# A change to a kernel

A Trainium2 kernel in Tile. Each change is traced through the code before it is run; then its result is given, and at the end why.

## The inputs

From the reference program:

~~~python
D_MODEL = 1024
BATCH = 1
SEQ = 512
DEPTH = 2
DEC_BATCH = 1
DEC_SEQ = 64
PAST_LEN = 1024
CHUNK = 64
EPS = 1e-6
GLA_HEADS = 4
GLA_KEY_DIM = D_MODEL // 2
GLA_VALUE_DIM = D_MODEL
GLA_DK = GLA_KEY_DIM // GLA_HEADS
GLA_DV = GLA_VALUE_DIM // GLA_HEADS
GLA_GATE_RANK = 16
GLA_GATE_NORM = 16.0
SSD_INNER = 2 * D_MODEL
SSD_HEADDIM = 64
SSD_HEADS = SSD_INNER // SSD_HEADDIM
SSD_GROUPS = 4
SSD_DSTATE = 128
CONV_WIDTH = 4
SSD_CONV_DIM = SSD_INNER + 2 * SSD_GROUPS * SSD_DSTATE
N_BRANCH = 2
IN_SPLITS = (GLA_KEY_DIM, GLA_KEY_DIM, GLA_VALUE_DIM, GLA_VALUE_DIM, GLA_GATE_RANK,
             SSD_INNER, SSD_CONV_DIM, SSD_HEADS, N_BRANCH * D_MODEL)
D_IN_PROJ = sum(IN_SPLITS)
PEER_HEADS = 8
PEER_NKEYS = 128
PEER_EXPERTS = PEER_NKEYS * PEER_NKEYS
PEER_DQ = 256
PEER_TOPK = 16
PEER_TOKEN_BLOCK = 128
kernel_name = "hybrid_gla_ssd_peer_streaming_step"
~~~

The reference program's inputs, by name, type and shape:

~~~text
x_prompt: float32 [1, 512, 1024]
x_sample: float32 [1, 64, 1024]
state_gla: float32 [2, 1, 4, 128, 256]
state_ssd: float32 [2, 1, 32, 64, 128]
state_conv: float32 [2, 1, 3, 3072]
c_prompt: float32 [1, 1024]
c_sample: float32 [1, 1024]
w_ada: float32 [2, 1024, 6144]
b_ada: float32 [2, 6144]
norm1_w: float32 [2, 1024]
w_in: float32 [2, 1024, 10288]
gla_gk_w2: float32 [2, 16, 512]
gla_gk_b: float32 [2, 512]
gla_norm_w: float32 [2, 256]
gla_proj: float32 [2, 1024, 1024]
ssd_conv_w: float32 [2, 4, 3072]
ssd_conv_b: float32 [2, 3072]
ssd_dt_bias: float32 [2, 32]
ssd_A_log: float32 [2, 32]
ssd_D: float32 [2, 32]
ssd_norm_w: float32 [2, 2048]
ssd_proj: float32 [2, 2048, 1024]
w_out: float32 [2, 1024, 1024]
norm2_w: float32 [2, 1024]
peer_wq: float32 [2, 1024, 2048]
peer_keys1: float32 [2, 8, 128, 128]
peer_keys2: float32 [2, 8, 128, 128]
peer_u: float32 [2, 16384, 1024]
peer_v: float32 [2, 16384, 1024]
final_norm_w: float32 [1024]
~~~

## The kernel

This version passes the check below. Parts that the changes do not touch are left out, as marked.

~~~python
import math
from contextlib import ExitStack
from itertools import islice
import concourse.bass as bass
import concourse.tile as tile
from concourse import mybir
from concourse._compat import with_exitstack
F32 = mybir.dt.float32
F32R = mybir.dt.float32r
I32 = mybir.dt.int32
U32 = mybir.dt.uint32
AF = mybir.ActivationFunctionType
ALU = mybir.AluOpType
PSUM = bass.MemoryType.PSUM
DRAM = bass.MemoryType.DRAM
P = 128
L = 2
D = 1024
KB = 8
NS = 64
NP = 512
T = NS + NP
HT = T // 2
EPS = 1e-6
TILES = [(0, NS)] + [(NS + P * i, P) for i in range(NP // P)]
NBLK = 128
EB = 128
GX = 32
GR = P // GX
GT = P + GX
TD = T - GT
QTILES = [(T - P, P)] + [(P * i, min(P, T - P - P * i)) for i in range((T - P + P - 1) // P)]
TG = 52
NG = TD // TG
GB = 8
LW = 4
UY = 6 * TD * 0.453e-3
# ... lines 38 to 48 stand in the diff
NC_ = 50
NF1, NF2 = 3, 3
FL, MA, MP = 1, 3, 2
AB = 2
MC = 1
SD = 1
GQ = 16
S1 = 58
R_GD = 0.38
R_GLA = 0.26
R_GN = 0.67
R_N0 = 0.9
R_N1 = 0.4
R_ADA = 0.44
SM = {}
_off = 0
for _n, _w in (("b_ada", 48), ("n1w", 8), ("n2w", 8), ("convw", 96), ("convb", 24), ("gkb", 4),
               ("gnw", 2), ("snw", 16), ("Dc", 16), ("prev", 72), ("fw", 8)):
    SM[_n] = (_off, _off + _w)
    _off += _w
NSM = _off
class Weights:
    def __init__(self, nc, raw, parts, raw_bufs, lead):
        self.nc, self.raw, self.parts = nc, raw, parts
        self.items, self.rt, self.sp = [], {}, {}
        self.nd = self.ns = 0
        self.rb, self.lead = raw_bufs, lead
        self.stop = 1 << 30
        self.dve = set()
        self.extra, self.nl = None, -1
        self.narrow = 1 << 30
    def widen(self, pool):
        self.extra, self.nl = pool, -1
        self.rb = 5 if pool else 3
    def add(self, aps, pool=None, tag="w"):
        for a in aps:
            self.items.append((a, self.parts if pool is None else pool, tag))
        return len(self.items) - len(aps)
    @staticmethod
    def width(a):
        return math.prod(a.shape[1:])
    def _load(self, i):
        a = self.items[i][0]
        self.nl += 1
        src = self.raw if self.extra is None or i >= self.narrow or self.nl % 5 < 3 else self.extra
        r = src.tile([P, self.width(a)], F32, name=f"raw{i}", tag="raw")
        self.nc.sync.dma_start(r if len(a.shape) == 2 else r.rearrange("p (b c) -> p b c", b=a.shape[1]), a)
        self.rt[i] = r
    def _split(self, i):
        a, pool, tag = self.items[i]
        pool = pool if pool is self.parts else pool[0]
        w = self.width(a)
        r = self.rt.pop(i)
# ... lines 102 to 106 left out
    def advance(self, upto):
        while self.ns < min(upto, self.stop, len(self.items)):
            while self.nd <= self.ns:
# ... lines 110 to 113 left out
        while self.nd < min(self.ns + (3 if self.nd >= self.narrow else self.rb), len(self.items)):
            self._load(self.nd)
            self.nd += 1
    def preload(self, upto):
        while self.nd < upto:
            self._load(self.nd)
            self.nd += 1
    def get(self, i):
        self.advance(i + 1 + self.lead)
        return self.sp.pop(i)
class Slots:
    def __init__(self, *tiles):
        self.free = list(tiles)
    def tile(self, shape, dtype, name=None, tag=None):
        return self.free.pop(0)[:, :shape[-1]]
def weave(main, *sides, drain=True):
    st = [[g, r, 0.0, True] for g, r in sides]
    for _ in main:
        for s in st:
            s[2] += s[1]
            while s[3] and s[2] >= 1.0:
                s[2] -= 1.0
                s[3] = next(s[0], None) is not None
# ... lines 137 to 140 left out
def pace(main, side):
    a = b = 0.0
    for t in main:
        a += t
        while b <= a:
            t = next(side, None)
# ... lines 147 to 155 left out
def hybrid_kernel(ctx, tc, A, O):
    nc = tc.nc
    PE, DV, AC, PO = nc.tensor, nc.vector, nc.scalar, nc.gpsimd
    ctx.enter_context(tc.manual_schedule())
    pool = lambda name, bufs=1, **k: ctx.enter_context(tc.tile_pool(name=name, bufs=bufs, **k))
    cst = pool("cst")
    hp = pool("hp")
# ... lines 163 to 167 left out
    def open_pairs(i):
        st = ExitStack()
        pairs[:] = [st, st.enter_context(tc.tile_pool(name=f"pp{i}", bufs=2, space=PSUM))]
# ... lines 171 to 193 left out
    fold = cst.tile([P, GX], F32, name="fold")
# ... lines 195 to 197 left out
    g_dram = [dram.tile([NG, P, (P + 16) * TG], F32, name=f"g_dram{l}") for l in range(L)]
    a_dram = [dram.tile([AH, P, TD], F32, name=f"a_dram{l}") for l in range(L)]
# ... lines 200 to 215 left out
    class SumSq:
# ... lines 217 to 220 left out
        def square(self, blk):
            sq = self.tp.tile([P, T], F32, name=f"{self.name}q{self.i}", tag=self.tag, bufs=self.bufs)
            AC.activation(sq, blk, AF.Square)
            self.pend.append(sq)
        def more(self, blk, eng=PO):
# ... lines 226 to 228 left out
        def block(self, b, blk):
            if b in (0, 6, 7):
                self.square(blk)
            else:
                self.more(blk, DV)
        def mm(self, keep=0):
            while len(self.pend) > keep:
                sq = self.pend.pop(0)
# ... lines 237 to 243 left out
    def modulate(x, r, sc, sh, name, t_, each):
        hi = hp.tile([P, KB, T], F32R, name=name + "hi", tag="hhi")
        lo = hp.tile([P, KB, T], F32R, name=name + "lo", tag="hlo")
# ... lines 247 to 259 left out
    def fan(blocks):
        def step(i, k, xh, xl):
            (hi, lo), mc, ps = blocks[i]
            ws = slice(k * mc, (k + 1) * mc)
            for j, (w, xx) in enumerate(((hi, xh), (hi, xl), (lo, xh))):
# ... lines 265 to 283 left out
    def cond_setup():
        c = cst.tile([P, KB, 2], F32, name="adac")
        nc.scalar.dma_start(c, A["cT"].rearrange("p (k s) -> p k s", s=2))
        for l in range(L):
            s_ = cst.tile([P, NSM], F32, name=f"sm{l}")
            nc.scalar.dma_start(s_, A["small"][l])
            sm.append(s_)
            mods.append(cst.tile([P, 48, 2], F32, name=f"mod{l}"))
# ... lines 292 to 297 left out
        silc.append(cp)
# ... lines 299 to 301 left out
    def ada_gen(tp, chunks, bufs):
# ... lines 303 to 315 left out
        for i, (l, n, kq) in enumerate(todo):
# ... lines 317 to 338 left out
            for c0, nm in ((2, "n1w"), (8, "n2w")):
                if n in (c0, c0 + 1):
                    o = 4 * (n - c0)
# ... lines 342 to 347 left out
    def mixer(l, x, r):
# ... lines 349 to 358 left out
        with tc.tile_pool(name=f"nm{l}", bufs=1) as tp:
            if x is None:
# ... lines 361 to 364 left out
                next(ada)
# ... lines 366 to 373 left out
                r = rstd_of(tp, sums, D, EPS, "x0")
# ... lines 375 to 379 left out
            alts[l][0].append(Slots(*(tp.tile([P, D], F32R, name=f"alt{l}_{i}") for i in range(2 * (NF1 - 2)))))
            W.stop = base + NF1
            pj = []
            for i in range(NF1):
                mc = 64 if i == 0 else P
                ps = pair(f"f{l}_{i}") if i == 2 else [pat(f"f{l}_{i}_{a}") for a in range(2)]
                pj.append((nxt(), mc, ps))
            t_ = tp.tile([P, KB, T], F32, name=f"nt{l}")
            hh, hl = modulate(x, r, sc1, sh1, f"n1_{l}", t_, fan(pj))
# ... lines 389 to 392 left out
        def proj(evac, src=None, nk=KB, mcols=P):
            xh, xl = src or (hh, hl)
            hi, lo = nxt()
            ps = ppt(f"pj{l}_{cur[0]}")
            for k in range(nk):
                ws = slice(k * mcols, (k + 1) * mcols)
                for j, (w, xx) in enumerate(((hi, xh), (hi, xl), (lo, xh))):
# ... lines 400 to 406 left out
        mst = ExitStack()
        bg = mst.enter_context(tc.tile_pool(name=f"bg{l}", bufs=1))
        def big(name, slot):
            return bg.tile([P, KB, T], F32, name=f"{name}{l}", tag=f"big{slot}")
        pfp = mst.enter_context(tc.tile_pool(name=f"pf{l}", bufs=2))
        sst = ExitStack()
        sg = sst.enter_context(tc.tile_pool(name=f"sg{l}", bufs=1))
        wk = sst.enter_context(tc.tile_pool(name=f"wk{l}", bufs=2))
# ... lines 415 to 433 left out
        for c0, n in TILES:
            DV.memset(rst[:, c0:c0 + 1], 0.0)
        att_sb = []
        for i in range(2):
            t_ = sg.tile([P, 4, P], F32, name=f"att{i}")
            PO.memset(t_, 0.0)
            att_sb.append(t_)
# ... lines 441 to 444 left out
        def gd_gen():
# ... lines 446 to 480 left out
            for t, (c0, n) in enumerate(TILES):
                pt = pat(f"dtp{l}_{t}")
                PE.transpose(pt[:n, 0:32], xx[:, c0:c0 + n], ident[o_, 32:64])
                PE.transpose(pt[:n, 32:64], dl[:, c0:c0 + n], ident[o_, 32:64])
# ... lines 485 to 489 left out
            for t, (c0, n) in enumerate(TILES):
# ... lines 491 to 497 left out
        vt = big("v", 1)[:, 0:8, :].rearrange("p k t -> p (k t)")[:, 0:4 * D].rearrange("p (t c) -> p t c", t=4)
        vs = sg.tile([NS, D], F32, name="vs", tag="Ss")
# ... lines 500 to 502 left out
        def v_evac(ps, b):
            f = pfp.tile([P, T], F32, name=f"vf{b}", tag="pf")
            AC.activation(halves(f), ps[:, :, :HT], AF.Copy)
            pend.append((b, f))
        def v_tr():
            while pend:
                b, f = pend.pop()
                pt, pu = pat(f"vp{l}_{b}"), pat(f"vu{l}_{b}")
                PE.transpose(pu[:NS, :P], f[:, 0:NS], ident)
                for t in range(4):
                    c0 = TILES[t + 1][0]
                    PE.transpose(pt[:, t * P:(t + 1) * P], f[:, c0:c0 + P], ident)
                DV.tensor_copy(vt[:, :, b * P:(b + 1) * P], pt.rearrange("p (t c) -> p t c", t=4))
                DV.tensor_copy(vs[:, b * P:(b + 1) * P], pu[:NS, :P])
        def qkv_gen():
# ... lines 518 to 520 left out
            for b in range(8):
                for i, _ in enumerate(proj(lambda ps: v_evac(ps, b))):
# ... lines 523 to 526 left out
        def conv(ps, cb, dst):
# ... lines 528 to 552 left out
            cq.extend([lambda: (tap(0), tap(1)), lambda: tap(2), act, fin])
        cq = []
        def staged(it):
            while True:
                if cq:
                    cq.pop(0)()
                if next(it, None) is None:
# ... lines 560 to 566 left out
        def gla_gen():
# ... lines 568 to 570 left out
            def prep(t):
                c0, n = TILES[t]
                cs = slice(c0, c0 + n)
                bs = bp[:, :, cs]
                mid, last = c0 + n // 2 - 1, c0 + n - 1
                qkt = hp.tile([P, 2, 4, P], F32, name=f"gqk{t}", tag="h2t")
                qik = wk.tile([P, 2, 4, P], F32, name=f"gqi{t}", tag="xw")
                def ex(src, sc, j):
                    e = wk.tile([P, 4, P], F32, name=f"ge{t}_{j}", tag="wt")[:, :, :n]
                    AC.activation(e, src, AF.Exp, scale=sc)
# ... lines 581 to 594 left out
            def scores(t):
# ... lines 596 to 598 left out
                qkt, qik, dec = pr.pop(t)
                at = pat(f"gat{l}_{t}").rearrange("p (h i) -> p h i", h=4)
# ... lines 601 to 615 left out
            for t, (c0, n) in enumerate(TILES):
                scores(t + 1)
                yield 1
                cs = slice(c0, c0 + n)
                zero = t == 1
                asb, kn, qik, dec = at_.pop(t)
                v = vtile(t)
                os_ = []
                for hb in range(2):
# ... lines 625 to 632 left out
                    os_.append(o)
# ... lines 634 to 651 left out
        def gla_norm():
            for h in range(4):
# ... lines 654 to 656 left out
                ss.more(qk[:, 2 * h + 1, :])
# ... lines 658 to 666 left out
        def ssd_gen(hf, xs, bc):
# ... lines 668 to 681 left out
            def mk_ab(t, g):
                if t < len(TILES) and t != 1:
# ... lines 684 to 687 left out
                    abq.append(ab)
            def prep(t):
                c0, n = TILES[t]
                cs = slice(c0, c0 + n)
                xd = hp.tile([P, 16, 64], F32, name=f"xd{t}", tag="h2t")
# ... lines 693 to 718 left out
            for t, (c0, n) in enumerate(TILES):
                cs = slice(c0, c0 + n)
                zero = t == 1
                xd, xw, bt, cbm, mb = pr.pop(t)
# ... lines 723 to 734 left out
                def intra(q, yi):
                    wt = wts.pop(q)
# ... lines 737 to 741 left out
                def inter(g):
                    ab = abq.pop(0)
# ... lines 744 to 816 left out
        gq = gate_gen(qk)
        weave(chain(conv_gen(1, xs1, bc1), islice(gq, GQ)), (ssd_gen(0, xs0, bc0), (31 + SD) / (46 + GQ)),
              (gla_norm(), R_GN))
        weave(chain(gq, gate_gen(xs0)), (ssd_gen(1, xs1, bc1), (31 + SD) / (S1 - GQ)))
        nc.sync.dma_start(O["conv"][l], cvo.rearrange("p a b c -> p (a b c)"))
        sst.close()
        mg = mst.enter_context(tc.tile_pool(name=f"mg{l}", bufs=1))
# ... lines 824 to 833 left out
        def norm_gen(xs, hf):
            for g in range(2):
                ss = SumSq(mg, 1, f"sn{l}_{hf}{g}", "ssq")
                for b in range(4):
                    (ss.more if b else ss.square)(xs[:, 4 * g + b, :])
# ... lines 839 to 851 left out
        if l == 0:
            ada = ada_gen(mg, [(0, n) for n in range(4, 12)] + [(1, n) for n in range(12)], 6)
            next(ada)
            side = [(ada, R_ADA)]
        weave(gate_gen(xs1), (chain(split_gen(oT, qk), norm_gen(xs0, 0)), R_N0))
        def sig_gen(src, out):
            for b in range(8):
# ... lines 859 to 863 left out
                yield from proj(lambda ps: out(b, th[0], ps), src)
# ... lines 865 to 889 left out
        ss = SumSq(mg, 3, f"n2s{l}", "ssq")
        def x_out(ps, b):
            for a, c, s in ((0, slice(0, NS), 0), (0, slice(NS, HT), 1), (1, slice(HT, T), 1)):
                pc = slice(c.start - a * HT, c.stop - a * HT)
                DV.scalar_tensor_tensor(x[:, b, c], ps[:, a, pc], ga1[:, b, s:s + 1], x[:, b, c],
                                        op0=ALU.mult, op1=ALU.add)
            if b >= 6:
                ss.mm()
            ss.block(b, x[:, b, :])
        for b in range(8):
            for _ in proj(lambda ps: x_out(ps, b), mT):
                pass
        nc.scalar.dma_start(xs_dram, x)
        spare = mg.tile([P, KB, T], F32R, name="spare", tag="phi")
        nt = mg.tile([P, KB, T], F32, name="n2t", tag="plo")
        sums = ss.sums()
        for g, _ in side:
            for _ in g:
                pass
        r = rstd_of(mg, sums, D, EPS, f"n2r{l}")
        alts[l][1].append(Slots(*(spare.rearrange("p k t -> p (k t)")[:, i * D:(i + 1) * D]
                               for i in range(2 * (NF2 - 2)))))
        W.stop = cur[0] + NF2
        pq = []
        for i in range(NF2):
            ps = pair(f"fq{l}_{i}") if i < 2 else [pat(f"fq{l}_{i}_{a}") for a in range(2)]
            pq.append((nxt(), P, ps))
        h2 = modulate(x, r, m[:, 32:40, :], m[:, 24:32, :], f"n2_{l}", nt, fan(pq))
        W.stop = 1 << 30
        W.advance(cur[0] + 1)
        mst.close()
        return h2, nxt, [q_[2] for q_ in pq]
    def v_plan():
        sums = [(1, 0, GB // 2)]
        for c in range(0, EB, GB):
            sums += [(0, c, c + GB), (1, c + GB // 2, min(c + GB // 2 + GB, EB))]
        return [(h, c, c == c0, c + 2 == c1) for h, c0, c1 in sums for c in range(c0, c1, 2)]
    def peer(l, h2, nxt, pq):
        hh, hl = h2
        m = mods[l]
        vpl = [None]
        plan = v_plan()
        ub, vb = {}, {}
        for i in range(AH):
            ub[i] = W.add([A["uT"][l, i]])
        for i, (h, c, _, _) in enumerate(plan):
            if AH <= i + LW < EB:
                ub[i + LW] = W.add([A["uT"][l, i + LW]])
            vb[i] = W.add([A["v"][l, c:c + 2, :, h * QF * P:(h + 1) * QF * P].rearrange("b e c -> e b c")],
                          *((vpl, "v") if i >= VF else ()))
            if VF < i < EB - LW and i % 4 < (2 if AH <= i + LW else 1):
                W.dve.add(vb[i])
# ... lines 942 to 947 stand in the diff
        gidx = hp.tile([P, P], I32, name=f"gidx{l}", tag="gidx")
        gw = hp.tile([P, P], F32, name=f"gw{l}", tag="gw")
        gidx2 = hp.tile([P, GX], I32, name=f"gidx2{l}", tag="gidx2")
        gw2 = hp.tile([P, GX], F32, name=f"gw2{l}", tag="gw2")
        def u_mm(b):
            hi, lo = W.get(ub[b])
            ps = pat(f"u{l}_{b}")
            ups[b] = ps
            for k in range(KB):
                ws = slice(k * P, (k + 1) * P)
                for j, (w, x) in enumerate(((hi, hh), (hi, hl), (lo, hh))):
                    PE.matmul(ps[:, :TD], w[:, ws], x[:, k, :TD], start=k == 0 and j == 0, stop=k == KB - 1 and j == 2)
                if k % 2 == 1 and k < KB - 1:
                    yield UY
        ups = {}
        def u_gen(b):
            yield from u_mm(b)
            ps = ups.pop(b)
            a = up.tile([P, TD], F32, name=f"ag{b}", tag="ag", bufs=3)
            AC.activation(a, ps[:, :TD], AF.Gelu)
            nc.scalar.dma_start(a_dram[l][b], a)
            yield UY
        def tokens(parts):
            for k in range(KB):
# ... lines 972 to 989 stand in the diff
                    steps.append((lambda j=j: begin(j), lambda j=j: use(j, gts.pop(j))))
            def then(*fs):
                steps.extend((None, f) for f in fs)
            def dot(a):
                return lambda j, g: DV.scalar_tensor_tensor(g, g, 1.0, hold, op0=ALU.mult, op1=ALU.mult,
                                                            accum_out=a[:, j:j + 1])
            def vadd(w):
                def use(j, g):
                    if j == 0:
                        DV.tensor_scalar(hold, g, w[:, 0:1], None, op0=ALU.mult)
                    else:
                        DV.scalar_tensor_tensor(hold, g, w[:, j:j + 1], hold, op0=ALU.mult, op1=ALU.add)
                return use
            def weigh(w, a):
# ... lines 1004 to 1012 stand in the diff
                    PE.matmul(hold[:, k * GX:(k + 1) * GX], keep["g"][:, k * P:(k + 1) * P], fold, start=True, stop=True)
            def add_x():
                hv = hold[:, :KB * GX].rearrange("p (k t) -> p k t", k=KB)
                DV.tensor_tensor(hv, hv, ga2[:, :, 1:2].to_broadcast([P, KB, GX]), op=ALU.mult)
                DV.tensor_tensor(acc[:, :, TD:T - P], hv, keep["x"], op=ALU.add)
            def turn():
                for k in range(KB):
                    PE.transpose(hold[:, k * P:(k + 1) * P], keep["g"][:, k * P:(k + 1) * P], ident)
            def add():
                for k in range(KB):
                    DV.scalar_tensor_tensor(acc[:, k, T - P:T], hold[:, k * P:(k + 1) * P], ga2[:, k, 1:2],
                                            keep["x"][:, k, :], op0=ALU.mult, op1=ALU.add)
            then(lambda: tokens([x[:, :, T - P:T] for x in (hh, hl)]))
            rows("u", gidx, dot(act))
            then(lambda: keep.update(r=[copies(x, i) for i, x in enumerate((hh, hl))]), None,
                 lambda: tokens(keep.pop("r")))
            rows("ux", gidx2, dot(act2))
            then(None, lambda: weigh(gw2, act2))
            rows("vx", gidx2, vadd(gw2))
# ... lines 1032 to 1045 stand in the diff
        nc.scalar.dma_start(keys, A["keys"][l])
        NQ = len(QTILES)
        s = t1.tile([P, NQ, 16, P], F32, name="s")
        v = t1.tile([P, NQ, 16, 16], F32, name="tv")
        ix = t1.tile([P, NQ, 16, 16], U32, name="tix")
        ixf = t1.tile([P, NQ, 8, 2, 16], F32, name="tixf")
        for ti, (c0, n) in enumerate(QTILES):
            if n < P:
                PO.memset(v[n:, ti], 0.0)
                PO.memset(ixf[n:, ti], 0.0)
        sc_q, tk_q = [], []
        def wq_evac(ps, b):
            qT = t1.tile([P, T], F32, name=f"qT{b}", tag="qT", bufs=3)
            for a in range(2):
                AC.activation(qT[:, H2[a]], ps[a][:, :HT], AF.Copy)
            sc_q.append((b, qT))
        def scores():
            while sc_q:
                b, qT = sc_q.pop(0)
                for t0 in range(0, NQ, 4):
                    ps = pat(f"sc{l}_{b}_{t0}")
                    for ti in range(t0, min(t0 + 4, NQ)):
                        c0, n = QTILES[ti]
                        PE.matmul(ps[:n, (ti - t0) * P:(ti - t0 + 1) * P], qT[:, c0:c0 + n], keys[:, b, :],
                                  start=True, stop=True)
                    n = min(QTILES[ti][1] for ti in range(t0, min(t0 + 4, NQ)))
                    w = min(4, NQ - t0)
                    AC.activation(s[:n, t0:t0 + w, b, :], ps[:n, :w * P].rearrange("p (t k) -> p t k", t=w), AF.Copy)
                tk_q.append(b)
        def top1():
            while tk_q:
                b = tk_q.pop(0)
                for ti, (c0, n) in enumerate(QTILES):
                    sb_ = s[:n, ti, b, :]
                    for j in range(2):
                        js = slice(8 * j, 8 * j + 8)
                        DV.max(v[:n, ti, b, js], sb_)
                        DV.max_index(ix[:n, ti, b, js], v[:n, ti, b, js], sb_)
                        if j == 0:
                            DV.match_replace(sb_, v[:n, ti, b, js], sb_, -3.0e38)
        def wq_gen():
            for b, ps in enumerate(pq):
                wq_evac(ps, b)
            for b in range(NF2, 16):
                hi, lo = nxt()
                ps = pair(f"wq{l}_{b}")
                for k in range(KB):
                    ws = slice(k * P, (k + 1) * P)
                    for j, (w, x) in enumerate(((hi, hh), (hi, hl), (lo, hh))):
                        for a in range(2):
                            PE.matmul(ps[a][:, :HT], w[:, ws], x[:, k, H2[a]],
                                      start=k == 0 and j == 0, stop=k == KB - 1 and j == 2)
# ... lines 1098 to 1103 left out
        bst = ExitStack()
        pb = bst.enter_context(tc.tile_pool(name=f"pb{l}", bufs=1, space=PSUM))
# ... lines 1106 to 1109 left out
        cidp = work[1][:, :8 * NC_].rearrange("p (h c) -> p h c", h=8)
        AC.activation(iotp, iota, AF.Copy)
        def top2_gen():
            yield 2.5
            scores()
            yield 2.5
            top1()
            yield 8
            cand = t1.tile([P, NQ, 8, NC_], F32, name="cand")
            cid = t1.tile([P, NQ, 8, NC_], F32, name="cid")
            for ti, (c0, n) in enumerate(QTILES):
                DV.tensor_copy(ixf[:n, ti].rearrange("p h s k -> p (h s) k"), ix[:n, ti])
            xv = ixf.rearrange("p t h s k -> p (t h) s k")
            DV.tensor_scalar(xv[:, :, 0, :], xv[:, :, 0, :], 128.0, None, op0=ALU.mult)
            vv = v.rearrange("p t (h s) k -> p (t h) s k", s=2)
            R = NQ * 8
            for eng, dst, src in ((DV, cand, vv), (DV, cid, xv)):
                dst = dst.rearrange("p t h c -> p (t h) c")
                o = 0
                for a, w in enumerate(LENS):
                    eng.tensor_tensor(dst[:, :, o:o + w], src[:, :, 0, a:a + 1].to_broadcast([P, R, w]),
                                      src[:, :, 1, 0:w], op=ALU.add)
                    o += w
                eng.tensor_tensor(dst[:, :, o:o + 8], src[:, :, 0, 8:16],
                                  src[:, :, 1, 0:1].to_broadcast([P, R, 8]), op=ALU.add)
            yield 6
            for ti, (c0, n) in enumerate(QTILES):
                sc = t1.tile([P, 8, 16], F32, name=f"tsc{ti}", tag="tsc", bufs=2)
                px = t1.tile([P, 8, 16], U32, name=f"tpx{ti}", tag="tpx")
                pf = t1.tile([P, 8, 16], F32, name=f"tpf{ti}", tag="tpf", bufs=2)
                eid = t1.tile([P, 8, 16], F32, name=f"teid{ti}", tag="teid", bufs=3)
                for h in range(8):
                    cd = cand[:n, ti, h, :]
                    for j in range(2):
                        js = slice(8 * j, 8 * j + 8)
                        DV.max(sc[:n, h, js], cd)
                        DV.max_index(px[:n, h, js], sc[:n, h, js], cd)
                        if j == 0:
                            DV.match_replace(cd, sc[:n, h, js], cd, -3.0e38)
                DV.tensor_copy(pf[:n], px[:n])
                DV.tensor_copy(cidp[:n], cid[:n, ti])
                yield 12.0 * n / P
                eqs = {}
                for h in range(8 + 3):
                    if h < 8:
                        eq = t1.tile([P, 16, NC_], F32, name=f"teq{ti}_{h}", tag="teq", bufs=4)
                        DV.tensor_tensor(eq[:n], pf[:n, h, :].unsqueeze(2).to_broadcast([n, 16, NC_]),
                                         iotp[:n, None, :NC_].to_broadcast([n, 16, NC_]), op=ALU.is_equal)
                        eqs[h] = eq
                    if 1 <= h < 9:
                        eq = eqs[h - 1]
                        DV.tensor_tensor(
# ... lines 1162 to 1168 stand in the diff
                if lag:
                    lag.pop(0)()
                lag.append(lambda ti=ti, c0=c0, n=n, g=g, tr=tr, eid=eid: tail(ti, c0, n, g, tr, eid))
                yield 4.5
            yield TL
            lag.pop(0)()
            yield 3 * TL
            while late:
                late.pop(0)()
        lag, late = [], []
        def tail(ti, c0, n, g, tr, eid):
            AC.activation(g, g, AF.Exp)
            rs = t1.tile([P, 8], F32, name=f"trs{ti}", tag="trs")
            DV.tensor_reduce(rs[:n], g, axis=mybir.AxisListType.X, op=ALU.add)
            DV.reciprocal(rs[:n], rs[:n])
            DV.tensor_tensor(g, g, rs[:n].unsqueeze(2).to_broadcast([n, 8, 16]), op=ALU.mult)
            ef = eid[:n].rearrange("p h k -> p (h k)")
            if ti == 0:
                DV.tensor_scalar(gidx, ef, float(l * EB * P), None, op0=ALU.add)
                return
            if c0 + n > TD:
                o = slice(TD - c0, TD - c0 + GX)
                ex = t1.tile([P, P], I32, name="tex")
                DV.tensor_scalar(ex[o], ef[o], float(l * EB * P), None, op0=ALU.add)
                for q in range(GR):
                    qs, js = slice(q * GX, (q + 1) * GX), slice(q * P // GR, (q + 1) * P // GR)
                    nc.sync.dma_start(gidx2[qs], ex[o, js])
                    nc.sync.dma_start(gw2[qs], tr[o, 2, js])
            ei = t1.tile([P, 2, P], I32, name=f"tei{ti}", tag="tei")
            DV.tensor_copy(ei[:n, 0, :], ef)
            DV.tensor_scalar(ei[:n, 1, :], ei[:n, 0, :], 127, None, op0=ALU.bitwise_and)
            DV.tensor_scalar(ei[:n, 0, :], ei[:n, 0, :], 7, None, op0=ALU.logical_shift_right)
            DV.tensor_copy(tr[:n, 0:2, :], ei[:n])
            while late:
                late.pop(0)()
            def tp():
                ps = pat(f"tt{l}_{ti}")
                for j in range(3):
                    PE.transpose(ps[:, j * P:j * P + n], tr[:n, j, :], ident[:n, :n])
                w = min(n, TD - c0)
                AC.activation(sT[:, :, c0:c0 + w], ps[:, :3 * P].rearrange("p (j c) -> p j c", j=3)[:, :, :w], AF.Copy)
            late.append(tp)
        gst = ExitStack()
        gtp = [None]
        def g_gen():
            gt = gtp[0]
            pend = []
            yield G0
            def finish(p):
                stg, q, oa, ob, gi = p
                ps = pat(f"gb{l}_{gi}_{q}").rearrange("p (t i) -> p t i", t=4)
                for j in range(4):
                    PE.matmul(ps[:, j, :], ob[:, j, :], oa[:, j, :], start=True, stop=True)
                AC.activation(stg[:, :, 4 * q:4 * q + 4], ps.rearrange("p t i -> p i t"), AF.Copy)
                if q == TG // 4 - 1:
                    n = P if gi < NG - 1 else P // 4
                    for i in range(0, P, n):
                        nc.scalar.dma_start(g_dram[l][gi, :, i * TG:(i + n) * TG],
                                            stg[:, i:i + n, :].rearrange("p i t -> p (i t)"))
            for gi in range(NG):
                stg = gt.tile([P, P, TG], F32, name=f"stg{gi}", tag="stg", bufs=2)
                for q in range(TG // 4):
                    t0 = gi * TG + q * 4
                    oa = gt.tile([P, 4, P], F32, name=f"oa{t0}", tag="oa", bufs=5)
                    ob = gt.tile([P, 4, P], F32, name=f"ob{t0}", tag="ob", bufs=5)
                    if q % 4 < 2:
                        DV.tensor_tensor(oa, sT[:, 0, t0:t0 + 4].unsqueeze(2).to_broadcast([P, 4, P]),
                                         iotp[:, None, :].to_broadcast([P, 4, P]), op=ALU.is_equal)
                    elif q % 4 == 2:
                        for j in range(4):
                            AC.activation(oa[:, j, :], iota, AF.Abs, scale=-1.0, bias=sT[:, 0, t0 + j:t0 + j + 1])
                        AC.activation(oa, oa, AF.Relu, scale=-1.0, bias=1.0)
                    else:
                        for j in range(4):
                            PO.tensor_scalar(oa[:, j, :], iota, sT[:, 0, t0 + j:t0 + j + 1], None, op0=ALU.is_equal)
                    for j in range(4):
                        tk = t0 + j
                        DV.tensor_scalar(ob[:, j, :], iotp, sT[:, 1, tk:tk + 1], sT[:, 2, tk:tk + 1],
                                         op0=ALU.is_equal, op1=ALU.mult)
# ... lines 1248 to 1253 stand in the diff
                yield GC
        def us_gen(a, b):
            for i in range(a, b):
                yield from u_gen(i)
        uit = us_gen(0, AH - UT)
        pace(uit, top2_gen())
        st.close()
        gtp[0] = gst.enter_context(tc.tile_pool(name=f"gt{l}", bufs=1))
        pace(uit, g_gen())
        for _ in chain(uit, us_gen(AH - UT, AH)):
# ... lines 1264 to 1275 stand in the diff
        W.widen(dst_.enter_context(tc.tile_pool(name=f"rq{l}", bufs=2)))
        gtile, ag, ws = {}, {}, {}
        def load_g(b):
            if b % 4 == 0 and b < EB:
                t_ = dp.tile([P, NG, 4 * TG], F32, name=f"gt{b}", tag="gt", bufs=2)
                nc.sync.dma_start(
                    t_, g_dram[l].rearrange("g p c -> p g c")[:, :, b * TG:(b + 4) * TG])
                for i in range(4):
                    gtile[b + i] = t_
        def load_a(b):
            if b < AH:
                a = dp.tile([P, TD], F32, name=f"ar{b}", tag="ag", bufs=4)
                nc.sync.dma_start(a, a_dram[l][b])
                ag[b] = a
        stages = []
        def weight(b):
            load_g(b + 3)
            load_a(b + 3)
            if b < AH:
                ps = pat(f"w{l}_{b}")
                AC.activation(ps[:, :TD], ag.pop(b), AF.Copy)
            else:
                ps = ups.pop(b)
                AC.activation(ps[:, :TD], ps[:, :TD], AF.Gelu)
            wh = dp.tile([P, TD], F32R, name=f"wh{b}", tag="wh", bufs=VB)
            wl = dp.tile([P, TD], F32R, name=f"wl{b}", tag="wl", bufs=VB)
            def mul():
                pv = ps[:, :TD].rearrange("p (g t) -> p g t", t=TG)
                o = b % 4 * TG
                DV.tensor_tensor(pv, pv, gtile.pop(b)[:, :, o:o + TG], op=ALU.mult)
            def high():
                AC.activation(wh, ps[:, :TD], AF.Copy)
            def low():
                DV.tensor_tensor(wl, ps[:, :TD], wh.bitcast(F32), op=ALU.subtract)
                ws[b] = (wh, wl)
            stages.extend([mul, high, low])
        def stage(n=1):
            for _ in range(n):
                if stages:
                    stages.pop(0)()
        def dense():
            load_g(0)
            for b in range(3):
                load_a(b)
            for b in range(LW):
                weight(b)
            stage(6)
            seen = set()
            for i, (h, c, begin, end) in enumerate(plan):
                b = i + LW
                if AH <= b < EB:
                    for _ in u_mm(b):
                        yield 6 * RU
                    yield 6 * RU
                if b < EB:
                    weight(b)
                if res and not begin:
                    residual(res.pop(0))
                    if end and res:
                        residual(res.pop(0))
                if h == 0 and c == EB - GB:
                    for _ in gat[0]:
                        pass
                vh, vl = W.get(vb[i])
                for q in range(QF):
                    d, ps = h * QF + q, accs[q]
                    for k in range(2):
                        wh, wl = ws[c + k]
                        ds_ = slice((k * QF + q) * P, (k * QF + q + 1) * P)
                        for j, (vv_, ww) in enumerate(((vh, wh), (vh, wl), (vl, wh))):
                            PE.matmul(ps, vv_[:, ds_], ww, start=begin and k == 0 and j == 0,
                                      stop=end and k == 1 and j == 2)
                    stage(3 if q == QF - 1 else 1)
                    if end:
                        done = c + 2
                        if done > (EB - 2 * GB if h == 0 else EB - 3 * GB // 2):
                            combine(d, ps, done == EB)
                        elif d not in seen:
                            seen.add(d)
                            DV.tensor_copy(acc[:, d, :TD], ps)
                        else:
                            DV.tensor_tensor(acc[:, d, :TD], acc[:, d, :TD], ps, op=ALU.add)
                        if done == (EB - 2 * GB if h == 0 else EB - 3 * GB // 2):
                            res.append(d)
                            xb[d] = dp.tile([P, TD], F32, name=f"xb{d}", tag="ag", bufs=4)
                            nc.sync.dma_start(xb[d], xs_dram[:, d, :TD])
                    yield 6
        res, xb = [], {}
        accs = [w_[:, :TD] for w_ in work] + [pat(f"va{l}_{i}")[:, :TD] for i in range(2)]
        ga2 = m[:, 40:48, :]
        sq_ = []
        def residual(b):
            t_ = xb.pop(b)
            for s_, c in ((0, slice(0, NS)), (1, slice(NS, TD))):
                DV.scalar_tensor_tensor(acc[:, b, c], acc[:, b, c], ga2[:, b, s_:s_ + 1], t_[:, c],
                                        op0=ALU.mult, op1=ALU.add)
        def combine(b, ps, last):
            for s_, c in ((0, slice(0, NS)), (1, slice(NS, TD))):
                DV.scalar_tensor_tensor(acc[:, b, c], ps[:, c], ga2[:, b, s_:s_ + 1], acc[:, b, c],
                                        op0=ALU.mult, op1=ALU.add)
            if last:
                if not sq_:
                    sq_.append(SumSq(dp, 3, f"xo{l}", "gt", 2))
# ... lines 1379 to 1391 stand in the diff
        ss = sq_[0]
        if l + 1 < L:
            nc.sync.dma_start(xs_dram, acc)
        r = rstd_of(acx, ss.sums(), D, EPS, f"xr{l}")
        W.widen(None)
        dst_.close()
        bst.close()
        if l + 1 < L:
            open_pairs(l + 1)
        ctx_x[0] = accp
        return acc, r
    ctx_x = [None]
    bases, alts = {}, {}
    def add_mixer(l):
        first, second = alts[l] = [], []
        w = [A["wgd"][l]] + [A["wblk"][l, i] for i in range(NBLK)]
        bases[l] = W.add(w[:2])
        W.add(w[2:NF1], first)
        q0 = 1 + NBLK - 16
        W.add(w[NF1:q0 + 2])
        W.add(w[q0 + 2:q0 + NF2], second)
        W.add(w[q0 + NF2:])
    add_mixer(0)
    cond_setup()
    x = r = None
    for l in range(L):
        x, r = peer(l, *mixer(l, x, r))
    for k in range(KB):
        if k % 3 == 2:
            AC.activation(x[:, k, :], x[:, k, :], AF.Copy, scale=smc(0, "fw")[:, k:k + 1])
            PO.tensor_mul(x[:, k, :], x[:, k, :], r)
        else:
            DV.scalar_tensor_tensor(x[:, k, :], x[:, k, :], smc(0, "fw")[:, k:k + 1], r, op0=ALU.mult, op1=ALU.mult)
        nc.sync.dma_start(O["y"][:, k, :], x[:, k, :])
    ctx_x[0].close()
def _lay(i):
    import numpy as np
    f = lambda a: np.ascontiguousarray(np.asarray(a, dtype=np.float32))
    g = {k: np.asarray(v) for k, v in i.items()}
    def blocks(w):
        n = w.shape[1] // P
        return w.reshape(w.shape[0] // P, P, n, P).transpose(2, 1, 0, 3).reshape(n, P, -1)
    def col(w):
        return w.reshape(-1, P).T
    A = {}
    x = np.concatenate([g["x_sample"][0], g["x_prompt"][0]], 0)
    A["xT"] = x.T.reshape(KB, P, T).transpose(1, 0, 2)
    c = np.concatenate([g["c_sample"], g["c_prompt"]], 0)
    A["cT"] = c.T.reshape(KB, P, 2).transpose(1, 0, 2).reshape(P, KB * 2)
    A["w_ada"] = g["w_ada"].reshape(L, KB, P, 12, 512).transpose(0, 3, 2, 1, 4)
    small, wblk, wgd = [], [], []
    for l in range(L):
# ... lines 1444 to 1446 left out
        gd = np.concatenate([gl, np.zeros((D, 16), w.dtype), dt], 1)
        wgd.append(gd.reshape(KB, P, 64).transpose(1, 0, 2).reshape(P, KB * 64))
        bx = blocks(xbc)
        bz, bg, bt = blocks(z), blocks(go), blocks(gt)
        gp, sp0, sp1 = blocks(g["gla_proj"][l]), blocks(g["ssd_proj"][l][:1024]), blocks(g["ssd_proj"][l][1024:])
        h0 = [16, 17, 20, 21] + list(range(8))
        h1 = [18, 19, 22, 23] + list(range(8, 16))
        seq = [blocks(q), blocks(k), blocks(v), bx[h0], bx[h1], bg, bz[:8], bz[8:],
               np.stack([bt[:8], gp], 1).reshape(16, P, -1), sp0,
               np.stack([bt[8:], sp1], 1).reshape(16, P, -1), blocks(g["w_out"][l]), blocks(g["peer_wq"][l])]
        wblk.append(np.concatenate(seq, 0))
# ... lines 1458 to 1460 left out
        small.append(np.concatenate([
# ... lines 1462 to 1473 left out
    A["u"] = g["peer_u"].reshape(L * EB * P, D)
    A["v"] = g["peer_v"].reshape(L, EB, P, D)
    return {k: f(v) for k, v in A.items()}
_OUTS = {"y": (P, KB, T), "gla": (L, 2, P, 4, 256), "ssd": (L, 2, 2, P, 16, 64), "conv": (L, P, 144)}
def _unlay(r):
    import numpy as np
    y = np.asarray(r["y"]).transpose(1, 0, 2).reshape(D, T).T
# ... lines 1481 to 1495 left out
def kernel(**inputs):
    from concourse.bass_utils import run_bass_kernel_spmd as run
    A = _lay(inputs)
    nc = _build({k: v.shape for k, v in A.items()})
    r = run(nc, [{"in_" + k: v for k, v in A.items()}], core_ids=[0])
    return _unlay({k: r.results[0]["out_" + k] for k in _OUTS})
~~~

## The check

Each version is built for the chip and then run in the instruction-level simulator with its race detector on. The run must end, and the outputs must be finite and agree with the reference within bounds. A version can fail by a data race, a semaphore race, a deadlock, NaN or inf, wrong values, a read of memory that it has not written, or a refusal by the build. The simulator fills memory that was never written with NaN and refuses most reads of bytes that still belong to an earlier tile. Tile gives a tile its slot at its first write; tiles of one tag take their slots in the order in which the code first writes them, while other ready work may be reordered; a deadlock over slots is found when the kernel is built.

## Change 1, to the kernel above

~~~diff
--- before.py
+++ after.py
@@ -38,11 +38,13 @@
 VB = 8
 VF = 1
 LG = 5
-AH = 84
+LA = 2
+GE = 0.6
+AH = 100
 UT = 5
 QF = 4
 RU = 1.7
-GC = 1.02
+GC = 1.8
 G0 = 4
 TL = 3.0
 LENS = [16, 8, 5, 4, 3, 2, 2, 2]
@@ -942,6 +944,8 @@
         W.stop = vb[VF]
         if l + 1 < L:
             add_mixer(l + 1)
+        accp = ExitStack()
+        gq = accp.enter_context(tc.tile_pool(name=f"gq{l}", bufs=LA + 1))
         pst = ExitStack()
         up = pst.enter_context(tc.tile_pool(name=f"up{l}", bufs=1))
         sT = up.tile([P, 3, TD], F32, name="sT")
@@ -972,18 +976,20 @@
                 for i, x in enumerate(parts):
                     PE.matmul(hold[:, k * P:(k + 1) * P], x[:, k, :], identr, start=i == 0, stop=i == 1)
         def copies(x, i):
-            r = gp.tile([P, KB, P], F32R, name=f"rep{i}", tag="g")
+            r = late_[0].tile([P, KB, P], F32R, name=f"rep{i}", tag="g")
             AC.activation(r.rearrange("p k (c t) -> p k c t", c=GR),
                           x[:, :, TD:TD + GX].unsqueeze(2).to_broadcast([P, KB, GR, GX]), AF.Copy)
             return r
         def gather():
-            act = dp.tile([P, P], F32, name="act")
-            act2 = dp.tile([P, GX], F32, name="act2")
+            act = hp.tile([P, P], F32, name="act", tag="act")
+            act2 = hp.tile([P, GX], F32, name="act2", tag="act2")
             table = {"u": A["u"], "v": A["v"].rearrange("l b e d -> (l b e) d")}
-            steps, gts, keep = [], {}, {}
+            steps, gts, keep, cnt = [], {}, {}, [0]
             def rows(name, idx, use):
                 def begin(j):
-                    g = gts[j] = gp.tile([P, D], F32, name=f"g{name}{j}", tag="g")
+                    cnt[0] += 1
+                    src = gq if not late_ or cnt[0] % (LG + 2) <= LA else late_[0]
+                    g = gts[j] = src.tile([P, D], F32, name=f"g{name}{j}", tag="g")
                     PO.indirect_dma_start(out=g, out_offset=None, in_=table[name[0]],
                                           in_offset=bass.IndirectOffsetOnAxis(ap=idx[:, j:j + 1], axis=0))
                 for j in range(idx.shape[1]):
@@ -1004,9 +1010,9 @@
                 AC.activation(a, a, AF.Gelu)
                 DV.tensor_mul(w, w, a)
             def copy(c0, c1):
-                keep["g"] = gp.tile([P, D], F32, name=f"gacc{c0}", tag="g")
+                keep["g"] = late_[0].tile([P, D], F32, name=f"gacc{c0}", tag="g")
                 AC.activation(keep["g"], hold, AF.Copy)
-                keep["x"] = gp.tile([P, KB, c1 - c0], F32, name=f"xg{c0}", tag="g")
+                keep["x"] = late_[0].tile([P, KB, c1 - c0], F32, name=f"xg{c0}", tag="g")
                 nc.sync.dma_start(keep["x"], xs_dram[:, :, c0:c1])
             def fold_x():
                 for k in range(KB):
@@ -1032,14 +1038,23 @@
             then(None, lambda: copy(TD, T - P), None, fold_x, add_x, lambda: weigh(gw, act))
             rows("v", gidx, vadd(gw))
             then(None, lambda: copy(T - P, T), None, turn, add)
-            n = len(steps) + LG
-            gat.append(n)
+            gat[1] = len(steps) + LG
             yield 1
-            for i in range(n):
-                for s_, k in ((i, 0), (i - LG, 1)):
-                    if 0 <= s_ < len(steps) and steps[s_][k]:
-                        steps[s_][k]()
+            begun = used = 0
+            while used < len(steps):
+                if begun < len(steps):
+                    if steps[begun][0]:
+                        steps[begun][0]()
+                    begun += 1
+                if begun - used > (LG if late_ else LA) or begun == len(steps):
+                    if steps[used][1]:
+                        steps[used][1]()
+                    used += 1
+                gat[1] -= 1
                 yield 1
+        gat, late_ = [None, 0], []
+        gat[0] = gather()
+        next(gat[0])
         st = ExitStack()
         t1 = st.enter_context(tc.tile_pool(name=f"pk{l}", bufs=1))
         keys = t1.tile([P, 16, P], F32, name="keys")
@@ -1162,7 +1177,11 @@
                             eq[:n], eq[:n], cidp[:n, h - 1:h, :].to_broadcast([n, 16, NC_]), op=ALU.mult)
                     if h >= 3:
                         DV.tensor_reduce(eid[:n, h - 3, :], eqs.pop(h - 3)[:n], axis=mybir.AxisListType.X, op=ALU.add)
-                    yield 2.95 if h < 8 else 0.98
+                    more = 0.0
+                    if ti >= 2 and h % 2:
+                        next(gat[0])
+                        more = 1.25
+                    yield (2.95 if h < 8 else 0.98) + more
                 tr = t1.tile([P, 3, P], F32, name=f"ttr{ti}", tag="ttr", bufs=3) if ti else None
                 g = (gw if ti == 0 else tr[:, 2, :])[:n].rearrange("p (h k) -> p h k", h=8)
                 DV.tensor_tensor(g, sc[:n], sc[:n, :, 0:1].to_broadcast([n, 8, 16]), op=ALU.subtract)
@@ -1248,6 +1267,8 @@
                     pend.append((stg, q, oa, ob, gi))
                     if len(pend) > 3:
                         finish(pend.pop(0))
+                    if int((gi * (TG // 4) + q + 1) * GE) > int((gi * (TG // 4) + q) * GE):
+                        next(gat[0])
                     yield GC
             for p in pend:
                 finish(p)
@@ -1264,12 +1285,11 @@
             pass
         gst.close()
         pst.close()
-        accp = ExitStack()
         acx = accp.enter_context(tc.tile_pool(name=f"acx{l}", bufs=1))
         acc = acx.tile([P, KB, T], F32, name=f"acc{l}")
         dst_ = ExitStack()
         dp = dst_.enter_context(tc.tile_pool(name=f"dp{l}", bufs=1))
-        gp = dst_.enter_context(tc.tile_pool(name=f"gp{l}", bufs=LG + 2))
+        late_.append(dst_.enter_context(tc.tile_pool(name=f"gp{l}", bufs=LG + 1 - LA)))
         vpl[0] = dst_.enter_context(tc.tile_pool(name=f"vp{l}", bufs=3))
         W.stop, W.lead = (bases[l + 1] + 2 if l + 1 < L else 1 << 30), 2
         W.narrow = W.stop - 2
@@ -1379,13 +1399,11 @@
                 if b >= 6:
                     sq_[0].mm()
                 sq_[0].block(b, acc[:, b, :])
-        gat = []
-        gat.append(gather())
-        next(gat[0])
+        more = gat[1] + 2
         whole = sum(24 + 24 * RU * (AH <= i + LW < EB) for i in range(len(plan) - 6 - 2))
         done = 0.0
         for n in dense():
-            done += n * (gat[1] + 2) / whole
+            done += n * more / whole
             while done >= 1.0:
                 done -= 1.0
                 next(gat[0], None)
~~~

### Trace

1. Hunks in the diff's order.
- Constants: new `LA = 2` and `GE = 0.6`; `AH` becomes 100; `GC` becomes 1.8 (a pacing yield only).
- `peer` opens `accp` and the SBUF pool `gq` with `bufs=LA + 1` before `pst`.
- `copies` takes `rep0` and `rep1` from `late_[0]`, tag "g".
- `act` and `act2` move to `hp`; `rows.begin` picks `gq` or `late_[0]` by `cnt`.
- `copy` takes `gacc` and `xg` from `late_[0]`, tag "g".
- The gather loop keeps `begun` and `used`; `gat`, `late_` and the first `next` come before the `t1` pool.
- `top2_gen` and `g_gen` call `next(gat[0])`.
- The pool `gp` (7 slots) becomes the late pool with `bufs=LG + 1 - LA`, 4 slots.
- Dense pacing uses `more = gat[1] + 2`.

2. Pool nesting. `gq` enters `accp`, then `pst` opens and closes, then `acx` enters `accp`, then `dst_` opens. At the end `dst_.close()` comes before `accp` closes through `ctx_x`. The order is a stack. `gq` is three [128, 1024] F32 tiles, 12 KiB per partition, and is live during the top-k and `g_gen` phases. The total there cannot be formed, because other pools are left out. In the dense phase 3 + 4 slots equal the old 7.

3. Is any name read before it is bound at the early `next(gat[0])`? Up to its first `yield 1`, the generator allocates `act`, `act2`, builds `steps` and reads `idx.shape[1]`. `hold`, `acc`, `ga2` and `late_[0]` occur only inside functions that run later. `gat` and `late_` are bound just above. Where `hold` is allocated is left out; it would have to precede the first `tokens`.

4. Is `gidx` written before the first gather? QTILES is (448,128), (0,128), (128,128), (256,128), (384,64), so NQ = 5. At `ti` 0 the list `lag` is empty and tail 0 is appended. At `ti` 1 `lag.pop(0)()` runs tail 0, which does `DV.tensor_scalar(gidx, ef, ...)`. The new call needs `ti >= 2`. Program order puts the write first, and Tile draws the dependency. That closes it.

5. How many early iterations? In `top2_gen`, `ti` is 2, 3, 4 and h is 1, 3, 5, 7, 9, giving 15. In `g_gen`, NG = 416/52 = 8 and TG//4 = 13, so 104 trips, and int(62.4) gives 62. The total is 77.

6. Steps by index: 0 is `tokens`; 1..128 are the "u" rows; 129 is `copies`, 130 is None, 131 is `tokens(keep.pop("r"))`; 132..163 are the "ux" rows. After 77 iterations `begun` is 77 and `used` is 75. So `copies`, and with it `late_[0]`, is not reached early. `gidx2`, first needed at step 132, has been written by tail 4 long before.

7. Early slots in `gq`. At a begin of row s, steps through s-3 have been used, so the live tiles are s-2, s-1 and s: three tiles in three slots. This closes.

8. The switch to `late_`. For the "u" rows `cnt` equals the step index. Steps 75 and 76 are live in `gq`. `cnt` 77: 77 % 7 = 0, `gq`, third slot. `cnt` 78: remainder 1, `gq` again, while 75, 76 and 77 are all unused. Use 75 comes only when `begun - used > LG`, at `begun` 81. So the GpSimd gather of row 78 waits for a VectorE use written later.
Is that a cycle? `more` is 342 - 77 + 2 = 267 and `whole` is 120*24 + 24*40.8 = 3859.2, so each dense yield of 6 adds 0.415. Iteration 79 comes after yield 5 and iteration 81 after yield 10, in plan item 2. The VectorE work before use 75 needs V weights of items 0..2, whose splits are requested before gather 78, since `W.lead` is 2. The split requested in between is `vb[4]`, which `W.dve.add` assigns to DVE. No printed line makes use 75 depend on the stalled gather. The inversion can resolve by other engines running on, so it is only a possible fault.

9. Steady late state. After `begun` 81 the difference stays at 5 between iterations: a begin makes it 6, then one use follows. Live "u" rows number at most 6, spread over residues 0..2 in `gq` and 3..6 in the late pool. A row's slot predecessor is seven rows back and has already been used. This closes for rows alone.

10. Do `rep0` and `rep1` still fit? `copies` is used when `begun` after the begin is 135, because 135 - 129 = 6. Thus steps 132, 133 and 134 have begun: the first three "ux" gathers, `cnt` 129, 130 and 131. Remainders: 129 % 7 = 3, 130 % 7 = 4, 131 % 7 = 5. All exceed `LA`, so all three tiles are in `late_[0]`. Their uses are steps 132..134, still to come.
`copies` then writes `r = late_[0].tile([P, KB, P], F32R, name=f"rep{i}", tag="g")` twice. The tag is the same, 4 KiB each, with 4 slots. Three are held by unused "ux" rows and `rep0` takes the fourth. `rep1` has none.

11. Can anything free a slot for `rep1`? `rep0` is released after its last reader, step 131's `PE.matmul(hold[...], x[:, k, :], identr, start=i == 0, stop=i == 1)`. That loop takes both parts for each k, so completing `hold` needs `rep1`. The first "ux" row is released by `dot(act2)`, whose `DV.scalar_tensor_tensor(g, g, 1.0, hold, ...)` reads the `hold` that step 131 writes. The other two "ux" rows have the same reader.
Hence `rep1` waits for a slot; every holder waits for step 131's products; step 131 waits for `rep1`. This is a data cycle, and letting ready work run ahead does not break it. Free `gq` slots do not help: `copies` names `late_[0]`.

12. Does it depend on the pacing? `cnt` at step 132 is 129 whatever the early count, because every "u" row adds one, and the lag is 5 by then. The old pool had 7 slots, against three rows plus two copies, which fitted. The `copy(TD, T - P)` place: "vx" rows end at `cnt` 192; when `copy` is used, one "v" row has begun, `cnt` 193, 193 % 7 = 4, late. With `gacc` and `xg` that makes three of four slots, which fits. The last `copy` follows all rows and fits as well.

13. New operands. `act` and `act2` are SBUF tiles written through `accum_out`. The gathers are indirect DMAs issued from GpSimd, where the Trainium skill's DMA page places indirect DMAs. `hold` is the one PSUM input of each `dot`, within the PSUM page's limit of one PSUM tensor input per VectorE instruction. No illegal operand appears.

14. Weighing. The switch in step 8 is an inversion that other engines may resolve. Steps 10 and 11 give a slot cycle that holds in any order, in the first layer already: five tiles needed at once in four slots of tag "g", where none can be released before the fifth is written. The space total, which could not be formed, is the remaining alternative. The forecast is a deadlock over slots, found when the kernel is built, with `rep1` as the waiting tile.

Verdict before the run: it deadlocks (chance of passing: 4 in 100).

### Result

The version deadlocked.

~~~text
DeadlockException: Deadlock detected!
Tile rep1_18916 (needed by I-18917, InstActivation from kernel.py::980) is waiting for a slot of tag 'g' of pool 'gp0' (bufs=4); all of that tag's slots are held by gux0_18854, gux1_18892, gux2_18910, rep0_18914.
Tile raw271_18928 (needed by I-18929, InstDMACopy from kernel.py::97) is waiting for a slot of tag 'raw' of pool 'rq0' (bufs=2); all of that tag's slots are held by raw266_18691, raw267_18740.
If the tiles on a line above must be live at the same time, raise bufs= for their tag or give some of them another tag.
  line 1517, in kernel: nc = _build({k: v.shape for k, v in A.items()})
  line 1511, in _build: with tile.TileContext(nc) as tc:
~~~

## Trying a fix

Steps 10 and 11 found it: `rep1` waits on `gp0`'s four slots, held by `gux0`, `gux1`, `gux2` and `rep0`; the `raw271` line likely follows. `gq`'s three slots are free there, so they supply the copies. `gacc` and `xg` move too, because row 195 would meet them in a full late pool.

~~~diff
--- before.py
+++ after.py
@@ -977,5 +977,5 @@
                     PE.matmul(hold[:, k * P:(k + 1) * P], x[:, k, :], identr, start=i == 0, stop=i == 1)
         def copies(x, i):
-            r = late_[0].tile([P, KB, P], F32R, name=f"rep{i}", tag="g")
+            r = gq.tile([P, KB, P], F32R, name=f"rep{i}", tag="g")
             AC.activation(r.rearrange("p k (c t) -> p k c t", c=GR),
                           x[:, :, TD:TD + GX].unsqueeze(2).to_broadcast([P, KB, GR, GX]), AF.Copy)
@@ -1011,7 +1011,7 @@
                 DV.tensor_mul(w, w, a)
             def copy(c0, c1):
-                keep["g"] = late_[0].tile([P, D], F32, name=f"gacc{c0}", tag="g")
+                keep["g"] = gq.tile([P, D], F32, name=f"gacc{c0}", tag="g")
                 AC.activation(keep["g"], hold, AF.Copy)
-                keep["x"] = late_[0].tile([P, KB, c1 - c0], F32, name=f"xg{c0}", tag="g")
+                keep["x"] = gq.tile([P, KB, c1 - c0], F32, name=f"xg{c0}", tag="g")
                 nc.sync.dma_start(keep["x"], xs_dram[:, :, c0:c1])
             def fold_x():
~~~

Rows 126 to 128 have been used when both copies take `gq` slots. Row 132 goes late, row 133 takes the third `gq` slot, and row 134 comes after step 131 releases the copies. `gacc` and `xg` fit alike beside row 196. No slot is added, so space stays the same. The wait of row 78 from step 8 remains, though the run got past it in layer 0. Later faults in layer 1 or in values are the risk; passing is likely. Chance of passing: 83 in 100.

The patched version passed the check.

The pass confirms that drawing the copies from `gq` breaks the cycle; the patched version was not run on a chip. The patch cures the fault for the check and keeps the early gathers and the split pool. The `gacc` and `xg` lines were not tested alone: row 195 would have waited for `fold_x`, a wait with no cycle in the printed lines. Row 78's wait in `rows` remains, and so does the like wait of row 79 for the use of row 76.

## Why change 1 failed

A tile can be written only when its own tag in its own pool has a free slot; the check's rule gives the slot at the first write. A free slot of the same tag in another pool does not count, so of the tiles that must be live together, those drawn from one pool under one tag must fit that pool's own slots. Before the change one pool of seven slots served rows and copies alike, whichever rows were live.

On a chip. The build stops while the instructions are being ordered, so no program exists and nothing reaches a chip.

On a chip. The build stops while the instructions are being ordered, so no program exists and nothing reaches a chip.

The trace in hindsight. Steps 10 and 11 decided it. Step 12 concludes too early at "which makes three of four slots, which fits": that counts only the moment of the copy. Rows 193, 194 and 195 have remainders 4, 5 and 6 and begin before `fold_x` is used, so with `gacc` and `xg` five tiles want four slots. `fold_x` can still free `gacc`, so no cycle shows (not run alone). Step 8's inversion was passed in layer 0, since `gux0` was reached, and the patched version keeps it and passes in both layers. The space total that step 2 could not form and the allocation of `hold` that step 3 left open are not changed by the patch, so the passing run shows that neither was a fault.

To carry over. When one tile pool is split into two and a fixed rule picks the pool, recount the live tiles per pool at each special step, including rows already begun and rows that begin before the release, and not just the sum of the slots.
